# A change to a kernel

A Trainium2 kernel in Tile. Each change is traced through the code before it is run; then its result is given, and at the end why.

## The inputs

From the reference program:

~~~python
D_MODEL = 1024
BATCH = 1
SEQ = 2048
DEPTH = 1
DEC_BATCH = 1
DEC_SEQ = 64
PAST_LEN = 1024
CHUNK = 64
D_MIX = D_MODEL
HEAD_DIM = 64
D_ATTN = D_MIX // 2
D_CMLP = D_MIX - D_ATTN
N_HEADS = D_ATTN // HEAD_DIM
N_KV_HEADS = 2
GQA_GROUP = N_HEADS // N_KV_HEADS
D_KV = N_KV_HEADS * HEAD_DIM
WINDOW = 128
N_PREV_CHUNKS = WINDOW // CHUNK
ROPE_DIM = HEAD_DIM // 4
ROPE_THETA = 500000.0
CMLP_BLOCK = 128
CMLP_GROUP_DIM = 64
CMLP_GROUPS = D_CMLP // CMLP_GROUP_DIM
D_IN = D_ATTN + 2 * D_KV + 2 * D_CMLP
D_FF = ((-(-8 * D_MODEL // 3) + 255) // 256) * 256
ALPHA = (2 * DEPTH) ** 0.25
BETA = (8 * DEPTH) ** -0.25
LN_EPS = 1e-5
NEG_INF = -1e30
kernel_name = "hybrid_swa_sink_chunk_gmlp_stream_step"
_first_inputs = setup_inputs
_narrow_inputs = setup_inputs
~~~

The reference program's inputs, by name, type and shape:

~~~text
x_prompt: float32 [1, 2048, 1024]
x_sample: float32 [1, 64, 1024]
cache_win_k: float32 [1, 1, 128, 2, 64]
cache_win_v: float32 [1, 1, 128, 2, 64]
w_in: float32 [1, 1024, 1792]
ln_v_g: float32 [1, 512]
ln_v_b: float32 [1, 512]
attn_sinks: float32 [1, 8]
w_spatial: float32 [1, 8, 128, 128]
b_spatial: float32 [1, 8, 128]
norm_attn_g: float32 [1, 512]
norm_cmlp_g: float32 [1, 512]
w_out: float32 [1, 1024, 1024]
ln1_g: float32 [1, 1024]
ln1_b: float32 [1, 1024]
w_gate_up: float32 [1, 1024, 5632]
w_down: float32 [1, 2816, 1024]
ln2_g: float32 [1, 1024]
ln2_b: float32 [1, 1024]
~~~

## The kernel

This version passes the check below. Parts that the changes do not touch are left out, as marked.

~~~python
from contextlib import ExitStack
import concourse.bass as bass
import concourse.tile as tile
from concourse import mybir
from concourse._compat import with_exitstack
from concourse.masks import make_identity
F32 = mybir.dt.float32
F32R = mybir.dt.float32r
AF = mybir.ActivationFunctionType
ALU = mybir.AluOpType
AX = mybir.AxisListType
PSUM = bass.MemoryType.PSUM
DRAM = bass.MemoryType.DRAM
P = 128
D = 1024
KD = D // P
NP = 16
NT = 17
SEQ = 2048
DEC = 64
TOK = SEQ + DEC
DFF = 2816
NFF = DFF // P
ALPHA = 2.0 ** 0.25
EPS = 1e-5
GRP = {"A": (0, 512), "B": (512, 256), "C": (768, 512), "D": (1280, 512)}
NB = 4
TB = (512, 512, 512, 576)
NHX = TB[-1] // 2
TILES = tuple(tuple(range(4 * b, 4 * b + (5 if b == NB - 1 else 4))) for b in range(NB))
def rows(t):
    return P if t < NP else DEC
@with_exitstack
def hybrid_step(ctx: ExitStack, tc: tile.TileContext, x_prompt, x_sample, xT_prompt, xT_sample, cache_kT, cache_v, w_in,
                ln_v_g, ln_v_b, sinks, w_spatialT, vecs, w_out, w_gate_up, w_down, ln2_g, ln2_b, rope,
                y_prompt, y_sample, wk_p, wv_p, nk_s, nv_s, nvm_s):
    nc = tc.nc
    ctx.enter_context(tc.manual_schedule())
    x_prompt, x_sample = x_prompt[0], x_sample[0]
    cache_v = cache_v[0, 0]
    w_in, w_out, w_down = w_in[0], w_out[0], w_down[0]
    y_prompt, y_sample = y_prompt[0], y_sample[0]
    def x_rows(t):
        return x_prompt[t * P:(t + 1) * P] if t < NP else x_sample
    const = ctx.enter_context(tc.tile_pool(name="const", bufs=1))
    dram = ctx.enter_context(tc.tile_pool(name="dram", bufs=1, space=DRAM))
    const.tile([P, 24], F32, name="pad")
    edge = ctx.enter_context(tc.tile_pool(name="edge", bufs=1, side="right"))
    edge.tile([P, 24], F32, name="edge")
    wpool = ExitStack()
    wp = wpool.enter_context(tc.tile_pool(name="wp", bufs=14, side="right"))
    cat_d = [dram.tile([P, KD, P], F32, name=f"cat_d{t}") for t in range(NT)]
    h_d = [dram.tile([P, KD, TB[b]], F32, name=f"h_d{b}") for b in range(NB)]
    hy_d = [dram.tile([P, D], F32, name=f"hy_d{t}") for t in range(NT)]
    ident = const.tile([P, P], F32, name="ident")
    make_identity(nc, ident)
    neg_half = const.tile([P, 1], F32, name="neg_half")
    nc.gpsimd.memset(neg_half, -0.5)
    ps1 = ctx.enter_context(tc.tile_pool(name="ps1", bufs=2, space=PSUM))
    warm = const.tile([P, 1], F32, name="warm")
    rstd_a = const.tile([P, NT], F32, name="rstd_a")
    vecT = const.tile([P, 32], F32, name="vecT")
    def rstd(out, var, m, pool):
        e = pool.tile([P, 1], F32, name="rs_e", tag="rs_e", bufs=4)
        nc.vector.tensor_scalar(e[:m], var, EPS, None, op0=ALU.add)
        nc.gpsimd.tensor_tensor(out=out, in0=e[:m], in1=neg_half[:m], op=ALU.pow)
    m1 = ExitStack()
    mp = m1.enter_context(tc.tile_pool(name="mp", bufs=2))
    def raw_tile(name):
        return mp.tile([P, 512], F32, name=name, tag="raw", bufs=4)
    PE, PP, PS, VR = 2, 2, 1, 3
    vv_t = {}
    x_t, xT, w_hl = {}, {}, {}
    def load_x(t):
        src = xT_prompt[t] if t < NP else xT_sample
        for h in range(2):
            x_t[t, h] = raw_tile("x").rearrange("p (k q) -> p k q", q=P)[:, :, :rows(t)]
            nc.sync.dma_start(out=x_t[t, h], in_=src[:, 4 * h:4 * h + 4])
    def split(hi, lo, src, on=None):
        nc.scalar.copy(hi, src)
        (on or nc.vector).tensor_tensor(out=lo, in0=src, in1=hi.bitcast(F32), op=ALU.subtract)
    w_raw = {}
    def step(g, k0):
        return 1 if g == "D" or (g == "A" and k0 == 0) else 1024 // GRP[g][1]
    def load_w(g):
        c0, n = GRP[g]
        kk = 2048 // n
        for k0 in range(0, KD, kk):
            st = step(g, k0)
            big = wp.tile([P, kk, n], F32, name=f"w{g}{k0}r", tag="W") if g != "D" else None
            for j in range(0, kk, st):
                raw = raw_tile("wraw").rearrange("p (k c) -> p k c", c=n) if g == "D" else big[:, j:j + st]
                nc.sync.dma_start(
                    out=raw, in_=w_in[(k0 + j) * P:(k0 + j + st) * P, c0:c0 + n].rearrange("(k p) c -> p k c", p=P))
                w_raw[g, k0 + j] = raw
            if g == "D":
                split_w(g, k0)
    def split_w(g, k0):
        n = GRP[g][1]
        kk = 2048 // n
        st = step(g, k0)
        hi = wp.tile([P, kk, n], F32R, name=f"w{g}{k0}h", tag="W")
        lo = wp.tile([P, kk, n], F32R, name=f"w{g}{k0}l", tag="W")
        for j in range(0, kk, st):
            split(hi[:, j:j + st], lo[:, j:j + st], w_raw.pop((g, k0 + j)))
            for i in range(st):
                w_hl[g, k0 + j + i] = (hi[:, j + i], lo[:, j + i])
    def xT_half(t, h):
        m = rows(t)
        hi = mp.tile([P, 4, P], F32R, name="xh", tag="xh", bufs=4)
        lo = mp.tile([P, 4, P], F32R, name="xl", tag="xl", bufs=4)
        split(hi[:, :, :m], lo[:, :, :m], x_t.pop((t, h)), nc.gpsimd if t > 1 else None)
        for j in range(4):
            xT[t, 4 * h + j] = (hi[:, j, :m], lo[:, j, :m])
    def mm3(out, parts):
        n = len(parts)
        for i, ((ah, al), (bh, bl)) in enumerate(parts):
            nc.tensor.matmul(out, ah, bh, start=(i == 0), stop=False)
            nc.tensor.matmul(out, ah, bl, start=False, stop=False)
            nc.tensor.matmul(out, al, bh, start=False, stop=(i == n - 1))
    def proj(t, g):
        n = GRP[g][1]
        pj = ps1.tile([P, 512], F32, name="pj", tag="pj")
        mm3(pj[:rows(t), :n], [(xT[t, k], w_hl[g, k]) for k in range(KD)])
        return pj
    qk_t, vd, uu, vm, kb, qT = {}, {}, {}, {}, {}, {}
    begun = {}
    def go(f, *a):
        g = begun.pop((f, a), None) or f(*a)
        if next(g, "end") is None:
            begun[f, a] = g
    def do_A(t):
        m = rows(t)
        pj = proj(t, "A")
        qk = qk_t[t] = (mp.tile([P, 2, 512], F32, name="qk", tag="uu", bufs=2).rearrange("p a b -> p (a b)")[:, :640] if t == 1 else
                        mp.tile([P, 640], F32, name="qk", tag="qk", bufs=1))
        yield
        nc.scalar.copy(qk[:m, 0:512].rearrange("p (j g d) -> p g j d", j=4, g=2),
                       pj[:m].rearrange("p (g j d) -> p g j d", g=2, j=4))
    def split_v(t, src, m):
        v = vd[t] = mp.tile([P, 2, 2, 64], F32R, name="vd", tag="vd", bufs=4)
        split(v[:m, :, 0], v[:m, :, 1], src.rearrange("p (g d) -> p g d", g=2))
    def key_buf(t):
        if t not in kb:
            kb[t] = mp.tile([P, 2, 2, 2 * P], F32R, name="kb", tag="kb", bufs=2)
        return kb[t]
    def do_B(t):
        m = rows(t)
# ... lines 149 to 155 left out
        t1 = mp.tile([P, 10, 16], F32, name="rt1", tag="rt1", bufs=1)
        t2 = mp.tile([P, 10, 16], F32, name="rt2", tag="rt2", bufs=1)
# ... lines 158 to 162 left out
        if t >= NP - 1:
            ko, vo = (wk_p, wv_p) if t < NP else (nk_s, nv_s)
            nc.gpsimd.dma_start(out=ko[0, 0], in_=qk[:m, 512:640].rearrange("p (g d) -> p g d", g=2))
            v = mp.tile([P, 512], F32, name="v", tag="vr", bufs=VR)[:, :P]
            nc.vector.tensor_copy(v[:m], pj[:m, 128:256])
            nc.gpsimd.dma_start(out=vo[0, 0], in_=v[:m].rearrange("p (g d) -> p g d", g=2))
    def qk_T(t):
        m = rows(t)
        qk = qk_t[t]
        pq = ps1.tile([P, 4, P], F32, name="qTp", tag="x", bufs=6)
        for j in range(4):
            nc.tensor.transpose(pq[:, j, :m], qk[:m, j * P:(j + 1) * P], ident[:m, :m])
        pk = ps1.tile([P, P], F32, name="kTp", tag="x", bufs=6)
        nc.tensor.transpose(pk[:, :m], qk[:m, 512:640], ident[:m, :m])
        yield
        q = qT[t] = mp.tile([P, 2, 2, 4, 64], F32R, name="qT", tag="qT", bufs=1)
# ... lines 179 to 190 left out
    def split_k(t, cols, src):
        k = key_buf(t)
        for g in range(2):
            own, other = slice(64 * g, 64 * g + 64), slice(64 - 64 * g, 128 - 64 * g)
            nc.scalar.copy(k[own, g, 0, cols], src[own])
            nc.scalar.copy(k[other, g, 0, cols], src[own])
            for half in (own, other):
                nc.vector.tensor_tensor(out=k[half, g, 1, cols], in0=src[own], in1=k[own, g, 0, cols].bitcast(F32), op=ALU.subtract)
    v_t = {}
    def do_C(t):
        m = rows(t)
        pj = proj(t, "C")
        pr = t // 2
        if pr not in uu:
            uu[pr] = mp.tile([P, 2, 512], F32, name="uu", tag="uu", bufs=2)
            vm[pr] = mp.tile([P, 2, 512], F32, name="vm", tag="vm", bufs=1)
        yield
        nc.scalar.activation(uu[pr][:m, t % 2], pj[:m], AF.Gelu_apprx_tanh)
    def do_D(t):
        m = rows(t)
        pj = proj(t, "D")
        yield
        v = mp.tile([P, 512], F32, name="vr", tag="vr", bufs=VR)
        nc.scalar.activation(v[:m], pj[:m], AF.Gelu_apprx_tanh)
        v_t[t] = v
    def norm_vm(t):
        m, v = rows(t), v_t.pop(t)
        st = mp.tile([P, 6], F32, name="vst", tag="vst", bufs=2)
        nc.vector.bn_stats(st[:m], v[:m])
        mv = mp.tile([P, 2], F32, name="vmv", tag="vmv", bufs=2)
        nc.vector.bn_aggr(mv[:m], st[:m])
        rs = mp.tile([P, 1], F32, name="vrs", tag="vrs", bufs=2)
# ... lines 223 to 229 left out
    def gate(pr, h):
# ... lines 231 to 233 left out
        pg = ps1.tile([P, 4, 2, 64], F32, name="pg", tag="x", bufs=6)
# ... lines 235 to 243 left out
    def gate_norm(pr):
# ... lines 245 to 248 left out
        for i, t in enumerate(ts_):
            sq = mp.tile([P, 512], F32, name="sq", tag="vr", bufs=VR)
            ss = mp.tile([P, 1], F32, name="css", tag="css", bufs=2)
            nc.scalar.activation(sq[:m], co[:m, i], AF.Square, accum_out=ss[:m])
            nc.vector.tensor_scalar(ss[:m], ss[:m], 1.0 / 512, None, op0=ALU.mult)
            rs = mp.tile([P, 1], F32, name="crs", tag="crs", bufs=2)
            rstd(rs[:m], ss[:m], m, mp)
            nc.vector.tensor_scalar(co[:m, i], co[:m, i], rs[:m], None, op0=ALU.mult)
    def gate_T(t):
        m, i = rows(t), t % 2
        co = co_t[t // 2]
        pc = ps1.tile([P, 4, P], F32, name="pc", tag="x", bufs=6)
        for j in range(4):
            nc.tensor.transpose(pc[:, j, :m], co[:m, i, j * P:(j + 1) * P], ident[:m, :m])
        yield
        cc = mp.tile([P, 4, P], F32, name="cc", tag="cat", bufs=3)
        nc.vector.tensor_copy(cc[:, :, :m], pc[:, :, :m])
        nc.sync.dma_start(out=cat_d[t][:, 4:8, :m], in_=cc[:, :, :m])
    co_t = {}
    soft, pe_t, pT_t, o_t, ca_t, sqr_t = {}, {}, {}, {}, {}, {}
    def spans(t):
        lo = 0 if t > 0 else P
        return (lo, 192), ((192 if t > 0 else 256, 384) if t < NP else None)
    def attn_S(t, g):
        kq = key_buf(t)
# ... lines 274 to 277 left out
        for p in range(2):
            s_ = ss[p] = ps1.tile([P, 384], F32, name="S", tag="x", bufs=6)
            for e, (c0, c1) in enumerate(both):
                q = qT[t][:, g, e, 2 * p:2 * p + 2].rearrange("p j q -> p (j q)")
                for part in range(2):
                    nc.tensor.matmul(s_[:, c0:c1], q, kq[:, g, part, c0 - P * e:c1 - P * e], start=(part == 0), stop=(part == 1))
        yield
        mx = mp.tile([P, 4], F32, name="mx", tag="mx", bufs=2)
        for p in range(2):
            s_ = ss[p]
            if t > 0 and odd:
                nc.vector.tensor_reduce(out=mx[:, 2 * p:2 * p + 2], in_=s_.rearrange("p (e c) -> p e c", e=2), op=ALU.max, axis=AX.X)
            else:
                for e, sp in enumerate(both):
                    nc.vector.tensor_reduce(out=mx[:, 2 * p + e:2 * p + e + 1], in_=s_[:, sp[0]:sp[1]], op=ALU.max, axis=AX.X)
        nm = mp.tile([P, 4], F32, name="nm", tag="nm", bufs=2)
        dd = mp.tile([P, 4], F32, name="dd", tag="dd", bufs=2)
# ... lines 295 to 297 left out
        es = mp.tile([P, 4], F32, name="es", tag="es", bufs=2)
        den = mp.tile([P, 4], F32, name="den", tag="den", bufs=2)
        pe = mp.tile([P, 2, 384], F32, name="pe", tag="pe", bufs=PE)
        nc.scalar.activation(es[:, sl], dd[:, sl], AF.Exp)
        for p in range(2):
            for e, sp in enumerate(both):
                i = 2 * p + e
                nc.scalar.activation(pe[:, p, sp[0]:sp[1]], ss[p][:, sp[0]:sp[1]], AF.Exp, scale=0.125,
                                     bias=nm[:, i:i + 1], accum_out=den[:, i:i + 1])
        soft[t, g] = es, den, pe
    def attn_N(t, g):
        es, den, pe = soft.pop((t, g))
        (e0, e1), odd = spans(t)
        both = ((e0, e1), odd) if odd else ((e0, e1),)
        sl = slice(0, 4) if odd else slice(0, 4, 2)
        nc.vector.tensor_tensor(out=den[:, sl], in0=den[:, sl], in1=es[:, sl], op=ALU.add)
        nc.vector.reciprocal(out=den[:, sl], in_=den[:, sl])
        for p in range(2):
            for e, sp in enumerate(both):
                i = 2 * p + e
                nc.vector.tensor_scalar(pe[:, p, sp[0]:sp[1]], pe[:, p, sp[0]:sp[1]], den[:, i:i + 1], None, op0=ALU.mult)
        pe_t[t, g] = pe
    def attn_T(t, g):
        pe = pe_t.pop((t, g))
        (e0, e1), odd = spans(t)
        mid = (P, 256) if (t > 0 and odd) else (P, 192)
        w = mid[1] - mid[0]
        hi, lo = (mp.tile([P, 2, 2, P], F32R, name=f"pT{s}", tag="pp", bufs=PP) for s in "hl")
        st = mp.tile([P, 2, 2, P], F32R, name="pTs", tag="ps", bufs=PS)
        whole = ps1.tile([P, 2, 2, P], F32, name="pTp", tag="x", bufs=6)
        halves = ps1.tile([P, 2, P], F32, name="pTp", tag="x", bufs=6)
# ... lines 329 to 344 left out
    def dup_v(t):
        vv = vv_t[t] = mp.tile([P, 2, 2, P], F32R, name="vv", tag="vv", bufs=1)
        for e, v in enumerate((vd[t], vd[t - 1]) if 0 < t < NP else (vd[t],)):
            for half in (slice(0, 64), slice(64, P)):
                nc.gpsimd.tensor_copy(vv[half, e].rearrange("p g d -> p (g d)"),
                                      v[64 * e:64 * e + 64].rearrange("p g s d -> p (g s d)"))
    def attn_PV(t, g):
        hi, lo, st = pT_t.pop((t, g))
        prev = vd[t - 1 if t < NP else "c"] if t > 0 else None
        o_t[t, g] = []
        for e in range(2 if spans(t)[1] else 1):
            o = ps1.tile([P, 2, 2, 64], F32, name=f"o{e}", tag="x", bufs=6)
            o_t[t, g].append(o)
            mm = []
            if e or t > 0:
                v = (vd[t] if e else prev)[:, g].rearrange("p s d -> p (s d)")
                mm = [(v, hi[:, e]), (v, lo[:, e])]
            if not e or t > 0:
                mm.append((vv_t[t][:, e, g], st[:, e]))
            for i, (v, x) in enumerate(mm):
                nc.tensor.matmul(o.rearrange("p a b q -> p (a b q)"), v, x, start=(i == 0), stop=(i == len(mm) - 1))
    def attn_O(t, g):
        os_ = o_t.pop((t, g))
        if g == 0:
            ca_t[t] = mp.tile([P, 4, P], F32, name="ca", tag="cat", bufs=3)
        ca = ca_t[t]
        sq = mp.tile([P, 512], F32, name="osq", tag="vr", bufs=VR)
        for e, o in enumerate(os_):
            rest = sq[0:64, 256 * e:256 * e + 256].rearrange("p (a b q) -> p a b q", a=2, b=2)
            nc.scalar.copy(rest, o[64:P])
# ... lines 375 to 378 left out
        if g == 0:
            return
        m = rows(t)
        sq = sq.rearrange("p (c q) -> p c q", c=4)[:, :, :m]
        nc.scalar.activation(sq, ca[:, :, :m], AF.Square)
        sr = sqr_t[t] = mp.tile([P, P], F32, name="sr", tag="sr", bufs=1)
        nc.vector.tensor_reduce(out=sr[:, :m], in_=sq.rearrange("p c q -> p q c"), op=ALU.add, axis=AX.X)
    def attn_end(t):
        m = rows(t)
        ca = ca_t.pop(t)
        nc.sync.dma_start(out=cat_d[t][:, 0:4, :m], in_=ca[:, :, :m])
        yield
        pr = ps1.tile([P, 2], F32, name="prm", tag="x", bufs=6)
        nc.tensor.matmul(pr[:m], sqr_t.pop(t)[:, :m], rms_w, start=True, stop=True)
        yield
        ms = mp.tile([P, 1], F32, name="ams", tag="ams", bufs=2)
        nc.vector.tensor_copy(ms[:m], pr[:m, 0:1])
        rstd(rstd_a[:m, t:t + 1], ms[:m], m, mp)
# ... lines 397 to 399 left out
    rms_w = mp.tile([P, 2], F32, name="rms_w", tag="rms_w", bufs=1)
# ... lines 401 to 403 left out
    sk = mp.tile([P, 8], F32, name="sk", tag="sk", bufs=1)
    nc.sync.dma_start(out=sk, in_=sinks[0:1, :].to_broadcast([P, 8]))
    rope_sb = mp.tile([P, NT, 32], F32, name="rope_sb", tag="rope", bufs=1)
    nc.sync.dma_start(out=rope_sb, in_=rope)
    split_w("A", 0)
    load_w("B")
    load_w("C")
    xT_half(1, 1)
    lnv_g = mp.tile([P, 512], F32, name="lnv_g", tag="lnv_g", bufs=1)
    nc.sync.dma_start(out=lnv_g, in_=ln_v_g[0:1, :].to_broadcast([P, 512]))
    xT_half(0, 1)
    split_w("A", 4)
    nsink = mp.tile([P, 2, 4], F32, name="nsink", tag="nsink", bufs=1)
    for r in range(2):
        rs_ = slice(64 * r, 64 * r + 64)
        for e in range(2):
            nc.vector.tensor_scalar(nsink[rs_, :, e::2], sk[rs_].rearrange("a (g p r) -> a g p r", g=2, p=2)[:, :, :, r],
                                    -1.0, None, op0=ALU.mult)
    go(do_A, 0)
    go(do_A, 1)
    nc.scalar.copy(warm, neg_half)
    wsT = mp.tile([P, 8, P], F32, name="wsT", tag="wsT", bufs=1)
    nc.sync.dma_start(out=wsT, in_=w_spatialT)
    nc.sync.dma_start(out=vecT, in_=vecs)
    split_w("B", 0)
    go(do_B, 0)
# ... lines 430 to 471 left out
    lnv_b = mp.tile([P, 512], F32, name="lnv_b", tag="lnv_b", bufs=1)
    nc.sync.dma_start(out=lnv_b, in_=ln_v_b[0:1, :].to_broadcast([P, 512]))
    go(attn_T, 0, 1)
    go(attn_O, 0, 0)
# ... lines 476 to 488 left out
    def cache_tile():
        ck = raw_tile("ck")[:, :P]
        nc.sync.dma_start(out=ck, in_=cache_kT)
        split_k(NP, slice(0, P), ck)
        cv = raw_tile("cv")[:, :P]
        nc.sync.dma_start(out=cv.rearrange("p (g d) -> p g d", g=2), in_=cache_v)
        split_v("c", cv, P)
    wo, wo_raw = {}, {}
    def load_wo(hf, n):
        for j in range(4):
            raw = raw_tile("woraw")
            nc.sync.dma_start(out=raw, in_=w_out[(4 * hf + j) * P:(4 * hf + j + 1) * P, n * 512:(n + 1) * 512])
            wo_raw[hf, n, j] = raw
    wo_hl = {}
    def split_wo(hf, n, js):
        if js[0] == 0:
            wo_hl[hf, n] = [wp.tile([P, 4, 512], F32R, name=f"wo{hf}{n}{s}", tag="W") for s in "hl"]
        hi, lo = wo_hl[hf, n]
        for j in js:
            split(hi[:, j], lo[:, j], wo_raw.pop((hf, n, j)), nc.gpsimd if j > 1 else None)
            wo[n, 4 * hf + j] = (hi[:, j], lo[:, j])
    cat_t, xr_t, po_t = {}, {}, {}
    def m2_load(t):
        m = rows(t)
        s = wp.tile([P, 2, D], F32, name="catx", tag="W")
        nc.sync.dma_start(out=s[:, 0].rearrange("p (k q) -> p k q", q=P)[:, :, :m], in_=cat_d[t][:, :, :m])
        nc.sync.dma_start(out=s[:m, 1], in_=x_rows(t))
        cat_t[t] = s
    def m2_split(t, ks=range(KD)):
        m = rows(t)
        s = cat_t[t][:, 0].rearrange("p (k q) -> p k q", q=P)
        if ks[0] == 0:
            xr_t[t] = wp.tile([P, 2, KD, P], F32R, name="cathl", tag="W")
        c = xr_t[t]
        for k in ks:
            gcol = vecT[:, 8 + k:9 + k]
            nc.scalar.activation(c[:, 0, k, :m], s[:, k, :m], AF.Copy, scale=gcol)
            nc.vector.scalar_tensor_tensor(out=c[:, 1, k, :m], in0=s[:, k, :m], scalar=gcol,
                                           in1=c[:, 0, k, :m].bitcast(F32), op0=ALU.mult, op1=ALU.subtract)
    def m2_mm(t, n):
        m = rows(t)
        c = xr_t[t]
        po = po_t[t, n] = [ps1.tile([P, 512], F32, name=f"po{h}", tag="x", bufs=6) for h in range(2)]
        for h in range(2):
            mm3(po[h][:m], [((c[:, 0, k, :m], c[:, 1, k, :m]), wo[n, k]) for k in range(4 * h, 4 * h + 4)])
    def m2_add(t, n):
        m = rows(t)
        ts_ = cat_t[t][:m, 1, n * 512:(n + 1) * 512]
        po = po_t.pop((t, n))
        nc.scalar.activation(ts_, ts_, AF.Copy, scale=ALPHA)
        nc.vector.scalar_tensor_tensor(out=ts_, in0=po[0][:m], scalar=rstd_a[:m, t:t + 1], in1=ts_, op0=ALU.mult, op1=ALU.add)
        nc.vector.tensor_tensor(out=ts_, in0=po[1][:m], in1=ts_, op=ALU.add)
    def m2_ln(t):
        m = rows(t)
        tt = cat_t[t][:, 1]
        st = const.tile([P, 2, 6], F32, name="hst", tag="hst", bufs=2)
        for n in range(2):
            nc.vector.bn_stats(st[:m, n], tt[:m, n * 512:(n + 1) * 512])
        mv = const.tile([P, 2], F32, name="hmv", tag="hmv", bufs=2)
        nc.vector.bn_aggr(mv[:m], st[:m])
        rs = const.tile([P, 1], F32, name="hrs", tag="hrs", bufs=2)
        rstd(rs[:m], mv[:m, 1:2], m, const)
        nc.vector.scalar_tensor_tensor(out=tt[:m], in0=tt[:m], scalar=mv[:m, 0:1], in1=gb_t[0][:m], op0=ALU.subtract, op1=ALU.mult)
        nc.vector.scalar_tensor_tensor(out=tt[:m], in0=tt[:m], scalar=rs[:m], in1=gb_t[1][:m], op0=ALU.mult, op1=ALU.add)
    gb_t = {}
    def m2_gains():
        for v in range(2):
            gb_t[v] = f1.tile([P, KD, P], F32, name="gb", tag="raw", bufs=4).rearrange("p k q -> p (k q)")
            for h in range(2):
                pt = ps1.tile([P, 4, P], F32, name="gbp", tag="pj")
                for j in range(4):
                    c = 16 + 8 * v + 4 * h + j
                    nc.tensor.transpose(pt[:, j], vecT[:, c:c + 1].to_broadcast([P, P]), ident)
                nc.scalar.activation(gb_t[v][:, h * 512:(h + 1) * 512], pt.rearrange("p j q -> p (j q)"), AF.Copy, scale=ALPHA)
    def m2_T(t):
# ... lines 564 to 566 left out
        if t == NT - 1:
            hT = f1.tile([P, KD, DEC], F32, name="hT", tag="hraw", bufs=4)
        for h in range(2):
            pt = ps1.tile([P, 4, P], F32, name="hTp", tag="pj")
# ... lines 571 to 575 left out
        o = (t - 4 * b) * P
        nc.scalar.dma_start(out=h_d[b][:, :, o:o + m], in_=hT[:, :, :m])
        nc.scalar.dma_start(out=hy_d[t][:m], in_=tt[:m])
        del cat_t[t]
    forms = {}
    def prep_steps(b):
        t = {}
        n = TB[b] // 2
        def half_tile(name, bufs):
            return f1.tile([P, 2 * NHX], F32, name=name, tag=name, bufs=bufs)[:, :2 * n].rearrange("p (k t) -> p k t", k=2)
        def load(key, kk, kh, sh):
            t[key, kk] = half_tile("hraw", 4)
            k0 = 4 * kh + 2 * kk
            nc.sync.dma_start(out=t[key, kk], in_=h_d[b][:, k0:k0 + 2, sh * n:(sh + 1) * n])
        def sub(out, x, y, kk):
            if (out, kk) not in t:
                t[out, kk] = half_tile("hsum", 2)
            nc.gpsimd.tensor_tensor(out=t[out, kk], in0=t[x, kk], in1=t[y, kk], op=ALU.subtract)
        def put(prod, key, kk):
            if kk == 0:
                forms[b, prod] = f1.tile([P, 8 * NHX], F32R, name=f"hf{prod}", tag=f"hf{prod}", bufs=1)[:, :8 * n].rearrange(
                    "p (s k t) -> p s k t", s=2, k=4)
            o = forms[b, prod][:, :, 2 * kk:2 * kk + 2]
            split(o[:, 0], o[:, 1], t[key, kk])
        for at_, fn, *args in (
                (-19, load, "b11", 0, 0), (-19, load, "b12", 0, 1), (-15, sub, "t", "b12", "b11"), (-7, put, 1, "b11"),
                (-5, put, 5, "t"), (-5, load, "b22", 1, 1), (-4, sub, "t", "b22", "t"), (-1, put, 6, "t"),
                (-4, sub, "b12", "b22", "b12"), (-2, put, 7, "b12"), (-1, load, "b21", 1, 0), (1, put, 2, "b21"),
                (0, sub, "t", "b21", "t"), (2, put, 4, "t"), (4, put, 3, "b22")):
            for kk in range(2):
                a = args if fn is load else args + [kk]
                if fn is load:
                    a = [args[0], kk] + args[1:]
                yield at_ + kk, lambda fn=fn, a=a: fn(*a)
    gu_raw, gu_src, wf = {}, {}, {}
    early, slabs = True, {}
    def slab(kind, n, make_):
        if not slabs.get(kind):
            t = make_()
            slabs[kind] = [t[:, i] for i in range(n)]
        return slabs[kind].pop(0)
    def slab_form():
        return slab("form", 2, lambda: wp.tile([P, 2, 2, 4, P], F32R, name="wf", tag="W"))
    def slab_piece(key):
        tag = "hraw" if key == 7 else "hsum"
        return f1.tile([P, 4, P], F32, name="wsum", tag=tag, bufs=4 if tag == "hraw" else 2)
    def load_gu(b, i):
        for w in range(2):
            raw = f1.tile([P, KD, P], F32, name="guraw", tag="raw", bufs=4)
            nc.sync.dma_start(out=raw, in_=w_gate_up[w, i])
            gu_raw[b, i, w] = raw
    def sources(b, i):
        g, u = gu_raw.pop((b, i, 0)), gu_raw.pop((b, i, 1))
        gu_src[b, i] = {1: g[:, 0:4], 2: g[:, 4:8], 4: u[:, 4:8], "u0": u[:, 0:4]}
    def sums(b, i, keys=(5, 6, 7)):
        src = gu_src[b, i]
        for key, x, y, op in ((5, "u0", 4, ALU.add), (6, 5, 1, ALU.subtract), (7, 1, "u0", ALU.subtract)):
            if key in keys:
                src[key] = slab_piece(key) if early else f2.tile([P, 4, P], F32, name="wsum", tag="wsum", bufs=3)
                nc.gpsimd.tensor_tensor(out=src[key], in0=src[x], in1=src[y], op=op)
    def form(b, i, prod):
        f = (slab_form if early else lambda: f2.tile([P, 2, 4, P], F32R, name="wf", tag="wf", bufs=7))()
        src = gu_src[b, i][prod]
        split(f[:, 0], f[:, 1], src, nc.gpsimd if prod in (1, 2) and made > EARLY else None)
        wf[b, i, prod] = f
        if prod == 6:
            if not early:
                gu_src[b, i][3] = src
                nc.gpsimd.tensor_tensor(out=src, in0=gu_src[b, i][2], in1=src, op=ALU.subtract)
        elif (b, i, prod) == (0, 0, 4):
            src = gu_src[b, i][3] = f2.tile([P, 4, P], F32, name="wsum", tag="wsum", bufs=3)
            for x, y, op in (("u0", 4, ALU.add), (3, 1, ALU.subtract), (2, 3, ALU.subtract)):
                nc.gpsimd.tensor_tensor(out=src, in0=gu_src[b, i][x], in1=gu_src[b, i][y], op=op)
    ff, acc, part = {}, {}, {}
    def tmp(name):
        if early:
            return slab("tmp", 2, lambda: f1.tile([P, 2, NHX], F32, name=name, tag="hraw", bufs=4))
        return f2.tile([P, NHX], F32, name=name, tag="tmp", bufs=6)
    def product(b, i, prod):
        n = TB[b] // 2
        w, h = wf.pop((b, i, prod)), forms[b, prod]
        bank = {1: "A", 6: "A", 7: "A", 4: "A", 2: "B", 5: "C", 3: "C"}[prod]
        new = prod in (1, 2, 5)
        if new:
            acc[i, bank] = ps1.tile([P, 512], F32, name=f"acc{bank}", tag="x", bufs=6)
        ps = acc[i, bank][:, :n]
        for k in range(4):
            wh, wl, hh, hl = w[:, 0, k], w[:, 1, k], h[:, 0, k, :n], h[:, 1, k, :n]
            nc.tensor.matmul(ps, wh, hh, start=(new and k == 0), stop=False, skip_group_check=not new)
            nc.tensor.matmul(ps, wh, hl, start=False, stop=False, skip_group_check=not new)
            nc.tensor.matmul(ps, wl, hh, start=False, stop=(k == 3), skip_group_check=not new)
        def keep(key):
            part[i, key] = tmp(key)
            nc.scalar.copy(part[i, key][:, :n], ps)
        def add(key, to):
            part[i, key] = a = part.pop((i, to))
            nc.vector.tensor_tensor(out=a[:, :n], in0=ps, in1=a[:, :n], op=ALU.add)
        def out(sh, g, u):
            nc.vector.tensor_tensor(out=g, in0=u, in1=g, op=ALU.mult)
            f = ff[b, i][:, :, sh * n:(sh + 1) * n]
            split(f[:, 0], f[:, 1], g)
        if prod == 1:
            keep("a0")
        elif prod == 6:
            keep("a1")
        elif prod == 7:
            keep("a2")
            part[i, "c22"] = a = part.pop((i, "a2"))
            nc.vector.tensor_tensor(out=a[:, :n], in0=acc[i, "C"][:, :n], in1=a[:, :n], op=ALU.add)
        elif prod == 2:
            add("c11", "a0")
            g = part[i, "c11"][:, :n]
            nc.scalar.activation(g, g, AF.Silu)
        elif prod == 4:
            ff[b, i] = f2.tile([P, 4 * NHX], F32R, name="ff", tag="ff", bufs=4)[:, :4 * n].rearrange("p (s t) -> p s t", s=2)
            out(0, part.pop((i, "c11"))[:, :n], ps)
        elif prod == 3:
            add("c12", "a1")
            g = part.pop((i, "c12"))[:, :n]
            nc.scalar.activation(g, g, AF.Silu)
            out(1, g, part.pop((i, "c22"))[:, :n])
    order = []
    for b in range(NB):
        for i in range(NFF):
            order.append((b, i, 1))
            if i:
                order += [(b, i - 1, 4), (b, i - 1, 3)]
            order += [(b, i, p) for p in (5, 6, 2, 7)]
        order += [(b, NFF - 1, 4), (b, NFF - 1, 3)]
    EARLY = 6
    LOOK = 5
    made = 0
    def make(upto):
        nonlocal made
        while made < min(upto, len(order)):
            b, i, p = order[made]
            if p == 1 and made:
                sources(b, i)
                if made > EARLY:
                    sums(b, i, (5, 6) if i else (5, 6, 7))
            form(b, i, p)
            if made == EARLY:
                sums(0, 1, (5, 6))
            made += 1
            if p == 3:
                if (b, i + 1) in gu_src and 7 not in gu_src[b, i + 1]:
                    sums(b, i + 1, (7,))
                nx = b * NFF + i + 2
                if nx < NB * NFF:
                    load_gu(nx // NFF, nx % NFF)
    for t in range(2, NP):
        a = t - 1
        go(do_A, t)
        go(do_A, t)
        go(norm_vm, a)
        go(attn_S, a, 1)
        go(attn_S, a, 1)
        go(norm_vm, a)
        go(do_B, t)
        if t + 1 < NT:
            xT_half(t + 1, 0)
        go(do_B, t)
        if t % 2 and t > 2:
            go(gate_T, t - 3)
        go(attn_T, a, 0)
        go(attn_end, a - 1)
        if t % 2 and t > 2:
            go(gate_T, t - 2)
        go(attn_S, a, 1)
        if t % 2 and t > 2:
            go(gate_T, t - 3)
        go(do_C, t)
        go(attn_T, a, 0)
        if t % 2 and t > 2:
            go(gate_T, t - 2)
        go(attn_T, a, 0)
        go(do_C, t)
        attn_PV(a, 0)
        if t + 2 < NT:
            load_x(t + 2)
        go(attn_end, a - 1)
        go(do_B, t)
        attn_N(a, 1)
        go(qk_T, t)
        go(attn_end, a - 1)
        go(attn_T, a, 1)
        if t + 1 < NT:
            xT_half(t + 1, 1)
        go(attn_O, a, 0)
        go(do_D, t)
        go(qk_T, t)
        go(qk_T, t)
        go(attn_T, a, 1)
        go(attn_S, t, 0)
        if t % 2 == 0:
# ... lines 771 to 896 left out
    f1 = fl.enter_context(tc.tile_pool(name="f1", bufs=1))
    m2_gains()
    for t in range(NT - 4):
# ... lines 900 to 910 left out
        if t == 6:
            prep = [f for _, f in sorted(prep_steps(0), key=lambda e: e[0])]
        if t >= 6:
            for _ in range(4):
# ... lines 915 to 944 left out
    m2_mm(16, 0)
    make(EARLY - 1)
    m2_T(14)
    m2_add(16, 0)
# ... lines 949 to 958 left out
    product(*order[4])
    make(EARLY)
    product(*order[5])
    assert not prep
    early = False
    wpool.close()
    f2 = fl.enter_context(tc.tile_pool(name="f2", bufs=1, side="right"))
    ln2g = f2.tile([P, D], F32, name="ln2g")
    nc.scalar.dma_start(out=ln2g, in_=ln2_g[0:1, :].to_broadcast([P, D]))
    ln2b = f2.tile([P, D], F32, name="ln2b")
    nc.scalar.dma_start(out=ln2b, in_=ln2_b[0:1, :].to_broadcast([P, D]))
    wd, d_raw = {}, {}
    def load_d(b, i, h):
        raw = f2.tile([P, 512], F32, name="draw", tag="draw", bufs=3)
        nc.sync.dma_start(out=raw, in_=w_down[i * P:(i + 1) * P, h * 512:(h + 1) * 512])
        d_raw[b, i, h] = raw
    def split_d(b, i, h):
        hl = f2.tile([P, 2, 512], F32R, name="wd", tag="wd", bufs=5)
        split(hl[:, 0], hl[:, 1], d_raw.pop((b, i, h)))
        wd[b, i, h] = hl
    def down(b, c, t, h, last=False):
        m, o = rows(t), (t - 4 * b) * P
        units[0] += 1
        on_x = units[0] % 3 == 0
        pd = ps1.tile([P, 512], F32, name="pd", tag="x" if on_x else "pj", bufs=6 if on_x else 2)
        mm3(pd[:m], [((ff[b, i][:, 0, o:o + m], ff[b, i][:, 1, o:o + m]), (wd[b, i, h][:, 0], wd[b, i, h][:, 1]))
                     for i in (2 * c, 2 * c + 1)])
        y = y_t[t][:m, h * 512:(h + 1) * 512]
        nc.vector.tensor_tensor(out=y, in0=pd[:m], in1=y, op=ALU.add)
    y_t, units = {}, [0]
    def new_y(t):
        m = rows(t)
        y_t[t] = f2.tile([P, D], F32, name="y", tag="y", bufs=5)
        nc.sync.dma_start(out=y_t[t][:m], in_=hy_d[t][:m])
    def moments(s_, m):
        s_["mv"] = f2.tile([P, 2], F32, name="ymv", tag="ymv", bufs=3)
        nc.vector.bn_aggr(s_["mv"][:m], s_["st"][:m])
        s_["rs"] = f2.tile([P, 2], F32, name="yrs", tag="yrs", bufs=3)
        rstd(s_["rs"][:m, 0:1], s_["mv"][:m, 1:2], m, f2)
    def stats(s_, z, m, h):
        if h == 0:
            s_["st"] = f2.tile([P, 2, 6], F32, name="yst", tag="yst", bufs=3)
        nc.vector.bn_stats(s_["st"][:m, h], z[h][:m])
    def shift_of(s_, m):
        mv, rs = s_["mv"], s_["rs"]
        nc.vector.scalar_tensor_tensor(out=rs[:m, 1:2], in0=mv[:m, 0:1], scalar=-1.0, in1=rs[:m, 0:1],
                                       op0=ALU.mult, op1=ALU.mult)
    def y_out(t):
        return y_prompt[t * P:(t + 1) * P] if t < NP else y_sample
    def finish_steps(t):
        s_, m = {}, rows(t)
        def z(h):
            return y_t[t][:, h * 512:(h + 1) * 512]
        def norm():
            shift_of(s_, m)
            nc.scalar.activation(y_t[t][:m], y_t[t][:m], AF.Identity, scale=s_["rs"][:m, 0:1], bias=s_["rs"][:m, 1:2])
        def gain():
            for h in range(2):
                nc.vector.tensor_tensor(out=z(h)[:m], in0=z(h)[:m], in1=ln2g[:m, h * 512:(h + 1) * 512], op=ALU.mult)
        def shift():
            for h in range(2):
                nc.gpsimd.tensor_tensor(out=z(h)[:m], in0=z(h)[:m], in1=ln2b[:m, h * 512:(h + 1) * 512], op=ALU.add)
            nc.sync.dma_start(out=y_out(t), in_=y_t.pop(t)[:m])
        return [lambda: stats(s_, (z(0), z(1)), m, 0), lambda: (stats(s_, (z(0), z(1)), m, 1), moments(s_, m)), norm, gain, shift]
    zs, zp, zm = {}, {}, {}
    def z_mm(k, h, i):
        t = TILES[-1][k]
        m, o = rows(t), k * P
        i += NFF - 2
        if i == NFF - 2:
            zp[k, h] = ps1.tile([P, 512], F32, name="zp", tag="x", bufs=6)
            zs[k, h] = y_t[t][:, h * 512:(h + 1) * 512]
        f, w, out = ff[NB - 1, i][:, :, o:o + m], wd[NB - 1, i, h], zp[k, h][:m]
        first, last = i == NFF - 2, i == NFF - 1
        nc.tensor.matmul(out, f[:, 0], w[:, 0], start=first, stop=False)
        nc.tensor.matmul(out, f[:, 0], w[:, 1], start=False, stop=False)
        nc.tensor.matmul(out, f[:, 1], w[:, 0], start=False, stop=last)
    def z_add(k, h):
        m = rows(TILES[-1][k])
        z = zs[k, h]
        nc.vector.tensor_tensor(out=z[:m], in0=zp.pop((k, h))[:m], in1=z[:m], op=ALU.add)
    def z_stats(k, h):
        m = rows(TILES[-1][k])
        stats(zm.setdefault(k, {}), (zs[k, 0], zs.get((k, 1))), m, h)
    def z_moments(k):
        m = rows(TILES[-1][k])
        moments(zm[k], m)
        zm[k]["sub"] = zm[k]["mv"][:m, 0:1], ALU.subtract
    def z_sum(k, h):
        m = rows(TILES[-1][k])
        if h == 0:
            zm[k] = {x: f2.tile([P, 2], F32, name=f"z{x}", tag=f"z{x}", bufs=3) for x in ("sum", "sq", "mv", "rs")}
        nc.scalar.activation(zs[k, h][:m], zs[k, h][:m], AF.Copy, accum_out=zm[k]["sum"][:m, h:h + 1])
    def z_mean(k):
        m = rows(TILES[-1][k])
        sm, mv = zm[k]["sum"], zm[k]["mv"]
        nc.vector.tensor_scalar(mv[:m, 0:1], sm[:m, 0:1], sm[:m, 1:2], -1.0 / D, op0=ALU.add, op1=ALU.mult)
        zm[k]["sub"] = mv[:m, 0:1], ALU.add
    def z_sq(k, h):
        m = rows(TILES[-1][k])
        sq = f2.tile([P, 512], F32, name="zsq", tag="wsum", bufs=3)
        nc.scalar.activation(sq[:m, :512], zs[k, h][:m], AF.Square, bias=zm[k]["mv"][:m, 0:1], accum_out=zm[k]["sq"][:m, h:h + 1])
    def z_var(k):
        m = rows(TILES[-1][k])
        sq, mv = zm[k]["sq"], zm[k]["mv"]
        nc.vector.tensor_scalar(mv[:m, 1:2], sq[:m, 0:1], sq[:m, 1:2], 1.0 / D, op0=ALU.add, op1=ALU.mult)
        rstd(zm[k]["rs"][:m, 0:1], mv[:m, 1:2], m, f2)
    def z_dve(k, h):
        m = rows(TILES[-1][k])
        z, s_, hs = zs[k, h], zm[k], slice(h * 512, (h + 1) * 512)
        mean, op = s_["sub"]
        nc.vector.scalar_tensor_tensor(out=z[:m], in0=z[:m], scalar=mean, in1=ln2g[:m, hs], op0=op, op1=ALU.mult)
        nc.vector.scalar_tensor_tensor(out=z[:m], in0=z[:m], scalar=s_["rs"][:m, 0:1], in1=ln2b[:m, hs], op0=ALU.mult, op1=ALU.add)
        nc.sync.dma_start(out=y_out(TILES[-1][k])[:, hs], in_=z[:m])
    def z_norm(k, h):
        m = rows(TILES[-1][k])
        z, s_ = zs[k, h], zm[k]
        mean, op = s_["sub"]
        nc.vector.scalar_tensor_tensor(out=s_["rs"][:m, 1:2], in0=mean, scalar=-1.0 if op == ALU.subtract else 1.0, in1=s_["rs"][:m, 0:1],
                                       op0=ALU.mult, op1=ALU.mult)
        nc.scalar.activation(z[:m], z[:m], AF.Identity, scale=s_["rs"][:m, 0:1], bias=s_["rs"][:m, 1:2])
    def z_pool(k, h):
        m = rows(TILES[-1][k])
        z, hs = zs[k, h], slice(h * 512, (h + 1) * 512)
        nc.gpsimd.tensor_tensor(out=z[:m], in0=z[:m], in1=ln2g[:m, hs], op=ALU.mult)
        nc.gpsimd.tensor_tensor(out=z[:m], in0=z[:m], in1=ln2b[:m, hs], op=ALU.add)
        nc.sync.dma_start(out=y_out(TILES[-1][k])[:, hs], in_=z[:m])
    make(EARLY + LOOK)
    todo = {}
    def at(pos, f):
        todo.setdefault(pos, []).append(f)
    start = {}
    for pos, o in enumerate(order):
        start[o] = pos
    NO = len(order) // NB
    for t in TILES[0]:
        at(6 + t, lambda t=t: new_y(t))
    for b in range(NB):
        first, last = b * NO, b == NB - 1
        for c in range(NFF // 2):
            p0 = start[b, 2 * c + 1, 3]
            d_load, d_split = (-8, -1, -5, -3), (-3, 5, -1, 4)
            if last and c == NFF // 2 - 1:
                d_load, d_split = (-12, -8, -12, -11), (-5, -1, -6, -4)
            for h in range(2):
                for i in (2 * c, 2 * c + 1):
                    at(p0 + d_load[2 * (i % 2) + h], lambda b=b, i=i, h=h: load_d(b, i, h))
                    at(p0 + d_split[2 * (i % 2) + h], lambda b=b, i=i, h=h: split_d(b, i, h))
            if c < NFF // 2 - 1:
                where = (2, 3, 4, 5, 7, 8, 9, 10, 12, 13) if last else (2, 4, 5, 7, 9, 10, 12, 13)
                for k, (h, t) in enumerate((h, t) for h in range(2) for t in TILES[b]):
                    at(p0 + where[k], lambda b=b, c=c, t=t, h=h: down(b, c, t, h))
            elif not last:
                new = list(TILES[b + 1])
                at(p0 + 3, lambda t=new.pop(0): new_y(t))
                for k, t in enumerate(TILES[b]):
                    for h in range(2):
                        at(p0 + (6, 7, 8, 9, 10, 11, 12, 13)[2 * k + h], lambda b=b, c=c, t=t, h=h: down(b, c, t, h))
                    steps = finish_steps(t)
                    for q, f in zip((7, 8, 9, 10, 11), steps):
                        at(p0 + 2 * k + q, f)
                    at(p0 + 2 * k + 13, lambda t=new.pop(0): new_y(t)) if new else None
        if not last:
            for pos, f in prep_steps(b + 1):
                at(first + NO - 1 + pos, f)
    for pos in range(EARLY, len(order)):
        b, i, p = order[pos]
        make(pos + 1 + LOOK)
        product(b, i, p)
        for f in todo.pop(pos, []):
            f()
    assert not todo
    z_mm(0, 1, 0)
    z_mm(0, 0, 0)
    z_mm(0, 0, 1)
    z_mm(0, 1, 1)
    z_mm(1, 1, 0)
    z_mm(1, 0, 0)
    z_mm(1, 0, 1)
    z_mm(1, 1, 1)
    z_mm(2, 0, 0)
    z_mm(2, 0, 1)
    z_mm(2, 1, 0)
    z_mm(2, 1, 1)
    z_add(0, 0)
    z_add(0, 1)
    z_sum(0, 0)
    z_sum(0, 1)
    z_mean(0)
    z_sq(0, 1)
    z_add(1, 0)
    z_sq(0, 0)
    z_var(0)
    z_mm(3, 0, 0)
    z_mm(3, 0, 1)
    z_add(1, 1)
    z_stats(1, 0)
    z_stats(1, 1)
    z_mm(4, 0, 0)
    z_norm(0, 1)
    z_mm(3, 1, 0)
    z_moments(1)
    z_mm(3, 1, 1)
    z_mm(4, 1, 0)
    z_pool(0, 1)
    z_add(2, 0)
    z_mm(4, 0, 1)
    z_mm(4, 1, 1)
    z_sum(2, 0)
    z_add(2, 1)
    z_dve(0, 0)
# ... lines 1170 to 1196 left out
_OUTS = [((1, 2048, 1024), 'float32'), ((1, 64, 1024), 'float32'), ((1, 1, 128, 2, 64), 'float32'),
         ((1, 1, 128, 2, 64), 'float32'), ((1, 1, 64, 2, 64), 'float32'), ((1, 1, 64, 2, 64), 'float32'),
         ((1, 1, 64, 8, 64), 'float32')]
def _rope_table():
    import numpy as np
    f = np.float32
    inv = np.power(f(500000.0), -np.arange(8, dtype=f) * f(2.0 / 16), dtype=f)
    pos = np.zeros((17, 128), f)
    pos[:16] = np.arange(2048, dtype=f).reshape(16, 128)
    pos[16, :64] = 1024 + np.arange(64, dtype=f)
    ang = pos[:, :, None] * inv
    c, s = np.cos(ang), np.sin(ang)
    return np.ascontiguousarray(np.concatenate([c, c, -s, s], -1).transpose(1, 0, 2).astype(f))
def _layout(inputs):
    import numpy as np
    a = {k: np.asarray(v) for k, v in inputs.items()}
    def features(x):
        return x.reshape(-1, KD, P).transpose(2, 1, 0)
    xp = a["x_prompt"][0].reshape(NP, P, KD, P).transpose(0, 3, 2, 1)
    cols = np.concatenate([a[n].reshape(-1, P) for n in ("b_spatial", "norm_attn_g", "norm_cmlp_g", "ln1_g", "ln1_b")]).T
    gu = a["w_gate_up"].reshape(KD, P, 2, NFF, P).transpose(2, 3, 1, 0, 4)
    named = [("x_prompt", a["x_prompt"]), ("x_sample", a["x_sample"]), ("xT_prompt", xp),
             ("xT_sample", features(a["x_sample"])), ("cache_kT", a["cache_win_k"].reshape(P, P).T),
             ("cache_v", a["cache_win_v"]), ("w_in", a["w_in"]), ("ln_v_g", a["ln_v_g"]), ("ln_v_b", a["ln_v_b"]),
             ("sinks", a["attn_sinks"]), ("w_spatialT", a["w_spatial"][0].transpose(2, 0, 1)), ("vecs", cols),
             ("w_out", a["w_out"]), ("w_gate_up", gu), ("w_down", a["w_down"]), ("ln2_g", a["ln2_g"]),
             ("ln2_b", a["ln2_b"]), ("rope", _rope_table())]
    return [(n, np.ascontiguousarray(v)) for n, v in named]
def kernel(**inputs):
    import numpy as _np
# ... lines 1227 to 1232 left out
    for name, a in _layout(inputs):
        arrays[f"in_{name}_dram"] = a
        args.append(nc.dram_tensor(f"in_{name}_dram", a.shape, _mybir.dt.from_np(a.dtype), kind="ExternalInput").ap())
    for i, (shape, dtype) in enumerate(_OUTS):
        dt = _mybir.dt.from_np(_np.dtype(dtype))
        args.append(nc.dram_tensor(f"out_{i}_dram", shape, dt, kind="ExternalOutput").ap())
    with _tile.TileContext(nc) as tc:
        hybrid_step(tc, *args)
    r = _run(nc, [arrays], core_ids=[0])
    return tuple(r.results[0][f"out_{i}_dram"] for i in range(len(_OUTS)))
~~~

## The check

Each version is built for the chip and then run in the instruction-level simulator with its race detector on. The run must end, and the outputs must be finite and agree with the reference within bounds. A version can fail by a data race, a semaphore race, a deadlock, NaN or inf, wrong values, a read of memory that it has not written, or a refusal by the build. The simulator fills memory that was never written with NaN and refuses most reads of bytes that still belong to an earlier tile. Tile gives a tile its slot at its first write; tiles of one tag take their slots in the order in which the code first writes them, while other ready work may be reordered; a deadlock over slots is found when the kernel is built.

## Change 1, to the kernel above

~~~diff
--- before.py
+++ after.py
@@ -52,6 +52,7 @@
     cat_d = [dram.tile([P, KD, P], F32, name=f"cat_d{t}") for t in range(NT)]
     h_d = [dram.tile([P, KD, TB[b]], F32, name=f"h_d{b}") for b in range(NB)]
     hy_d = [dram.tile([P, D], F32, name=f"hy_d{t}") for t in range(NT)]
+    wf_d = [[dram.tile([P, 2, 4, P], F32, name=f"wf_d{i}_{p}") for p in (3, 5, 6, 7)] for i in range(NFF)]
     ident = const.tile([P, P], F32, name="ident")
     make_identity(nc, ident)
     neg_half = const.tile([P, 1], F32, name="neg_half")
@@ -622,7 +623,8 @@
     def load_gu(b, i):
         for w in range(2):
             raw = f1.tile([P, KD, P], F32, name="guraw", tag="raw", bufs=4)
-            nc.sync.dma_start(out=raw, in_=w_gate_up[w, i])
+            k0 = 4 if b and w else 0
+            nc.sync.dma_start(out=raw[:, k0:], in_=w_gate_up[w, i][:, k0:])
             gu_raw[b, i, w] = raw
     def sources(b, i):
         g, u = gu_raw.pop((b, i, 0)), gu_raw.pop((b, i, 1))
@@ -634,10 +636,16 @@
                 src[key] = slab_piece(key) if early else f2.tile([P, 4, P], F32, name="wsum", tag="wsum", bufs=3)
                 nc.gpsimd.tensor_tensor(out=src[key], in0=src[x], in1=src[y], op=op)
     def form(b, i, prod):
-        f = (slab_form if early else lambda: f2.tile([P, 2, 4, P], F32R, name="wf", tag="wf", bufs=7))()
+        f = wf[b, i, prod] = (slab_form if early else lambda: f2.tile([P, 2, 4, P], F32R, name="wf", tag="wf", bufs=7))()
+        if prod in (3, 5, 6, 7):
+            kept = wf_d[i][(3, 5, 6, 7).index(prod)]
+            if b:
+                nc.sync.dma_start(out=f.bitcast(F32), in_=kept)
+                return
         src = gu_src[b, i][prod]
         split(f[:, 0], f[:, 1], src, nc.gpsimd if prod in (1, 2) and made > EARLY else None)
-        wf[b, i, prod] = f
+        if prod in (3, 5, 6, 7):
+            nc.sync.dma_start(out=kept, in_=f.bitcast(F32))
         if prod == 6:
             if not early:
                 gu_src[b, i][3] = src
@@ -711,14 +719,14 @@
             b, i, p = order[made]
             if p == 1 and made:
                 sources(b, i)
-                if made > EARLY:
+                if made > EARLY and b == 0:
                     sums(b, i, (5, 6) if i else (5, 6, 7))
             form(b, i, p)
             if made == EARLY:
                 sums(0, 1, (5, 6))
             made += 1
             if p == 3:
-                if (b, i + 1) in gu_src and 7 not in gu_src[b, i + 1]:
+                if b == 0 and (b, i + 1) in gu_src and 7 not in gu_src[b, i + 1]:
                     sums(b, i + 1, (7,))
                 nx = b * NFF + i + 2
                 if nx < NB * NFF:
@@ -1098,26 +1106,32 @@
         for c in range(NFF // 2):
             p0 = start[b, 2 * c + 1, 3]
             d_load, d_split = (-8, -1, -5, -3), (-3, 5, -1, 4)
+            if c in (0, NFF // 2 - 1):
+                d_load, d_split = (-8, -3, -5, -3), (-3, 1, -1, 1)
             if last and c == NFF // 2 - 1:
-                d_load, d_split = (-12, -8, -12, -11), (-5, -1, -6, -4)
+                d_load, d_split = (-12, -4, -12, -11), (-5, -1, -6, -4)
             for h in range(2):
                 for i in (2 * c, 2 * c + 1):
                     at(p0 + d_load[2 * (i % 2) + h], lambda b=b, i=i, h=h: load_d(b, i, h))
                     at(p0 + d_split[2 * (i % 2) + h], lambda b=b, i=i, h=h: split_d(b, i, h))
             if c < NFF // 2 - 1:
                 where = (2, 3, 4, 5, 7, 8, 9, 10, 12, 13) if last else (2, 4, 5, 7, 9, 10, 12, 13)
-                for k, (h, t) in enumerate((h, t) for h in range(2) for t in TILES[b]):
+                units_ = [(h, t) for h in range(2) for t in TILES[b]]
+                if c == 0 and b:
+                    units_.sort(key=lambda e: e[1])
+                    where = (3, 4, 6, 7, 9, 10, 12, 13, 14, 15)
+                for k, (h, t) in enumerate(units_):
                     at(p0 + where[k], lambda b=b, c=c, t=t, h=h: down(b, c, t, h))
             elif not last:
                 new = list(TILES[b + 1])
                 at(p0 + 3, lambda t=new.pop(0): new_y(t))
                 for k, t in enumerate(TILES[b]):
                     for h in range(2):
-                        at(p0 + (6, 7, 8, 9, 10, 11, 12, 13)[2 * k + h], lambda b=b, c=c, t=t, h=h: down(b, c, t, h))
+                        at(p0 + 4 + 2 * k + h, lambda b=b, c=c, t=t, h=h: down(b, c, t, h))
                     steps = finish_steps(t)
-                    for q, f in zip((7, 8, 9, 10, 11), steps):
+                    for q, f in zip((6, 7, 10, 11, 12), steps):
                         at(p0 + 2 * k + q, f)
-                    at(p0 + 2 * k + 13, lambda t=new.pop(0): new_y(t)) if new else None
+                    at(p0 + 2 * k + 14, lambda t=new.pop(0): new_y(t)) if new else None
         if not last:
             for pos, f in prep_steps(b + 1):
                 at(first + NO - 1 + pos, f)
~~~

### Trace

1. The hunks in order.
 - `wf_d`: 22 x 4 DRAM tiles [128,2,4,128] F32, uniquely named.
 - `load_gu`: for b>0 the second tensor loads only `raw[:, 4:]`, tag "raw".
 - `form`: products 3, 5, 6, 7 are stored to `wf_d` on sync for b=0 and loaded from it on sync for b>0. Tags "wf" and "W".
 - `make`: sums run only for b=0.
 - Schedule: draw/wd load and split positions change for c=0, c=10 and the last c. The down order for c=0, b>0 is sorted by t. Last-chunk downs, finish steps and `new_y` move (tags draw 3, wd 5, ff 4, y 5, pd).

2. `wf_d` is 88 x 512 KiB, about 46 MB of DRAM. No SBUF grows. Every name `wf_d{i}_{p}` is distinct.

3. Is each kept form written before it is loaded? `order` for b=0 holds products 5, 6, 7 and 3 for every i of 0..21, each through `form(0,i,p)`, which splits both halves of f and then stores the whole of f. Indices match because both sides use `(3,5,6,7).index(prod)`. The load for (1,i,p) is traced 154 orders later. The Trainium skill's DMA bandwidth and descriptors page says one queue does not order a read after a write; these are DRAM-pool tiles like `h_d`, so Tile puts a completion wait between them.

4. Does the DMA change the bits? Both sides are F32: `f.bitcast(F32)` and `kept`. That page says a float32r destination always casts and that casts need GpSimd; the bitcast avoids this, so a sync DMA is legal. The hi and lo values were already written as F32R, so the matmul reads identical bits. f is a [P,2,4,P] slab slice when early and a whole tile later; both have the shape of `kept`.

5. Is the unloaded half of u read? For b>0, `sources` names `"u0": u[:, 0:4]`, but only `sums` and the (0,0,4) branch read it. `sums` is behind `b == 0` in both places, and the `made == EARLY` call is for (0,1). `form` for b>0 reads keys 1, 2 and 4: g[0:4], g[4:8], u[4:8]. All are loaded. Key 3 of `gu_src` is absent for b>0, but `form` returns before reading it. Closed.

6. wf slots: at pos, `make(pos+6)` brings forms up to index pos+5. Form n takes the slot of form n-7, whose product ran at n-7, before position n-5. A b=0 store adds a reader traced right after the split. Early stores read slabs in wp; f2's reuse after `wpool.close()` waits on these readers too. "wsum" sees less traffic.

7. Position arithmetic: block i>0 starts at 5+7(i-1), so `start[b,2c+1,3]` = first+14c+14 for c<10 and first+153 for c=10. NO = 154, so the next batch's c=0 has p0 = old p0+15.

8. draw for c=0: loads at -8, -5, -3, -3; splits at -3, -1, 1, 1. At -3 split e0 is inserted before the two loads, so three are live. Fits. In c=10 of a non-last batch, e0 loads at c=9's +5, where only e1 remains. Fits. Every load precedes its split, also with -4 and -1 in the last chunk.

9. wd across c=10 into the next c=0: downs of c=10 run at 4..11. The next splits come at 12, 14, 16, 16: e0' has the fifth slot, the rest reuse freed ones. c=9 into c=10: the pair at +1 is c=9's +14, after its last down at 13. Good. The sorted c=0 downs use h=1 first at +4, and h=1 is split at +1.

10. wd from c=0 to c=1, b=1 or 2: h0 downs end at 12 and c=1 splits e0 at 11 (fifth slot), o0 at 13. Good. For b=3 there are ten units, at 3,4,6,7,9,10,12,13,14,15. Now h0 uses e0 and o0 until 14, and h1 until 15. c=1's o0 split at 13 needs a slot that is freed only by the down at 14, later in the code. Deadlock?

11. Follow the queues at first+27 and 28. ACT stops at the hi copy, DVE at the subtraction behind it. PE next has product(28) = (3,3): its form, index 28, was loaded at position 23. It accumulates in acc[3,"C"], whose DVE read in product 7 at 25 is earlier. Then the down at 28 reads ff 0 and 1, the c=0 wd tiles, and needs a pd slot. On pj, earlier pds were added before the stop. On x, acc[3,C] and acc[4,A] are the live ones; six allocations back is acc[3,A] at 19 or a pd of that time. acc[3,A] was read by DVE in product(27), before the stop. So PE reaches the down, frees e0, and ACT goes on. There is no cycle.

12. Does the build accept such a forward slot wait? In the passing code's last batch, c=10 splits its e1 at -1, which is c=9's +12, with h1 downs still at +13; the fifth-slot count there gives the same wait on a later down. Its draw loads at -12, -12, -11 also exceed three, since c=9's splits are at +4 and +5. So the builder resolves waits of this shape when the engine queues allow it.

13. New sync traffic behind that draw wait: in the last batch sync stops at position 141 until the split at 144, then again until 145. Behind it are wf loads for indices 147, 148, 149. Products up to 145 use forms made by 140, and ACT's form split of index 150 uses gu(21), loaded at 135. Nothing before the freeing splits needs a blocked load. No cycle.

14. ff: ff[i] is first written at 7i+6 for i up to 20. ff[4] at 34 takes ff[0]'s slot, last read at 29 at the latest. After c=10, ff(b+1,2) comes at p0+21 and the downs are over at 11. Good.

15. y: per tile, downs at 2k+4 and 2k+5, stats at 2k+6 and 2k+7, norm at 2k+10, output at 2k+12, `new_y` at 2k+14. Five slots hold. The next downs, counted from the old p0, are at 18,19 / 21,22 / 24,25 / 27,28 / 29,30; the new tiles arrive at 3, 14, 16, 18, 20. ymv/yrs live at most three at a time. For b=0, y arrives at 6..9. `assert not todo` holds: the last position is first+153.

16. PSUM: pds still alternate x and pj and each is evacuated at once. The left-out parts of attn_*, gate and m2_T do not touch the new names.

17. Weighing: no fault found. The riskiest new access is the b>0 form loaded by DMA through `f.bitcast(F32)` and read by F32R matmuls; it is closed by the full store `out=kept, in_=f.bitcast(F32)` for every kept b=0 form, plus Tile's dependency. The remaining doubts are the forward wd wait in step 10 and a builder rule on who may produce F32R data, on which the Trainium skill does not say. The forecast is a pass.

Verdict before the run: it passes the check (chance of passing: 77 in 100).

### Result

The version deadlocked.

~~~text
DeadlockException: Deadlock detected!
Tile draw_23174 (needed by I-23175, InstDMACopy from kernel.py::981) is waiting for a slot of tag 'draw' (without tag= or offset=, a tile's tag is its name) of pool 'f2' (bufs=3); all of that tag's slots are held by draw_23108, draw_23146, draw_23148.
If the tiles on a line above must be live at the same time, raise bufs= for their tag or give some of them another tag.
  line 1253, in kernel: with _tile.TileContext(nc) as tc:
~~~

## Trying a fix

`draw_23174` waits in `load_d`; the ids fit the last batch. There c=9's e1 (loaded at 139) is `draw_23108`, c=10's e0 and o0 (141) are `draw_23146` and `draw_23148`, and o1 (142) waits. Its slot comes from e1's split at 145. Behind o1 in the sync queue stand the form loads 148 and 149, which the change moved there. Form 150, product 2, is split by ACT at 145 before that e1 split, and tag "wf" takes first writes in code order, so ACT waits for sync and sync for ACT. Step 13 looked only at data. One repair is to keep draw waits off sync: o0 loads after o1's split at 144, and o1 after e1's at 145. Moving these two loads keeps the stored forms; no other printed draw load waits forward.

~~~diff
--- before.py
+++ after.py
@@ -1110,5 +1110,5 @@
                 d_load, d_split = (-8, -3, -5, -3), (-3, 1, -1, 1)
             if last and c == NFF // 2 - 1:
-                d_load, d_split = (-12, -4, -12, -11), (-5, -1, -6, -4)
+                d_load, d_split = (-12, -4, -9, -8), (-5, -1, -6, -4)
             for h in range(2):
                 for i in (2 * c, 2 * c + 1):
~~~

With p0 at 153, o0 loads at 144 and o1 at 145, each behind the c=9 split that frees its slot, and both before their own splits at 147 and 149. At most three draws are live, so sync reaches forms 148 and 149. The forward wd wait at 152 remains, but every form is made by then and the down at 153 frees the slot. The left-out tail is the main unknown; a pass is likely. Chance of passing: 86 in 100.

The patched version passed the check.

The run confirms that moving c=10's o0 and o1 loads behind the c=9 splits removes the deadlock, and that the wd wait at 152 is harmless in the check. It does not test the tag rule by itself, and the patched version was not run on a chip. The patch cures the fault for the check. It gives up lead: both draws load three positions later. No other printed load needs mending.

## Why change 1 failed

The deciding rule comes from the check's statement: tiles of one tag are first written in the order in which the code writes them, whichever engine writes them. A stopped sync queue therefore stops a later "wf" write on ACT that reads none of its data. The passing kernel had late draw splits too, but its wf tiles were never written from sync, so sync could stand until ACT had split.

On a chip. The build stops while the instructions are being ordered, so no program exists and nothing reaches a chip.

The trace in hindsight. Step 13 closed with "Nothing before the freeing splits needs a blocked load". It asked which products read the blocked forms, and for index 150 only about its `gu` source, never about the tag. The stated first-write order, applied to `make(pos + 1 + LOOK)` and the `todo` behind it, would have shown the cycle.

Step 12 leaned on the passing code: the same excess of draws was harmless there only because sync carried no wf writes. Its wd wait, for the split at 152 ahead of a down at 153, is counted correctly; the patched version keeps it and passes.

Step 8 says that e1 remains when chunk 10 of a non-last batch starts loading. The split at chunk 9's `+5` runs first, so no draw does. Step 8 does not count chunk 10's loads in the last batch, at 141 and 142, which exceed three; step 12 does. Step 16 says that the pds alternate between x and pj, but `units[0] % 3 == 0` puts only every third one on x.

To carry over. When a change puts some first writes of a tag on a DMA queue and leaves others on another engine, take every load on that queue that waits for a slot with such a write behind it, and check whether the instruction that frees the slot sits behind a still later first write of that tag.
